# A change to a kernel

A Trainium2 kernel in Tile for eight cores. Each change is traced through the code before it is run; then its result is given, and at the end why.

## The inputs

From the reference program:

~~~python
D_MODEL = 1024
BATCH = 1
SEQ = 1024
DEPTH = 1
D_SSM = D_MODEL
SSM_GROUP = 16
N_SSM_GROUPS = D_SSM // SSM_GROUP
SSM_STATE = 64
DT_MIN = 1e-3
DT_MAX = 1e-1
D_CONV = D_MODEL
CONV_WIDTH = 31
D_FF = ((8 * D_MODEL // 3 + 127) // 128) * 128
FFN_RESIDUAL_SCALE = 0.5
D_IN_PROJ = D_SSM + 2 * D_CONV + 2 * D_MODEL
RMS_EPS = 1e-6
LN_EPS = 1e-5
kernel_name = "macaron_s5_conformer_gated_hybrid"
~~~

The reference program's inputs, by name, type and shape, before any split over the cores:

~~~text
x: bfloat16 [1, 1024, 1024]
norm_ffn1_g: bfloat16 [1, 1024]
w_ffn1_up: bfloat16 [1, 1024, 5632]
w_ffn1_down: bfloat16 [1, 2816, 1024]
norm_mix_g: bfloat16 [1, 1024]
w_in: bfloat16 [1, 1024, 5120]
ssm_a_re: bfloat16 [1, 64, 64]
ssm_a_im: bfloat16 [1, 64, 64]
ssm_log_dt: bfloat16 [1, 64]
ssm_b_re: bfloat16 [1, 64, 64, 16]
ssm_b_im: bfloat16 [1, 64, 64, 16]
ssm_c_re: bfloat16 [1, 64, 16, 64]
ssm_c_im: bfloat16 [1, 64, 16, 64]
ssm_d: bfloat16 [1, 1024]
w_ssm_glu: bfloat16 [1, 1024, 2048]
conv_dw_w: bfloat16 [1, 31, 1, 1024]
conv_dw_b: bfloat16 [1, 1024]
conv_ln_g: bfloat16 [1, 1024]
conv_ln_b: bfloat16 [1, 1024]
w_conv_pw: bfloat16 [1, 1024, 1024]
w_out: bfloat16 [1, 1024, 1024]
norm_ffn2_g: bfloat16 [1, 1024]
w_ffn2_up: bfloat16 [1, 1024, 5632]
w_ffn2_down: bfloat16 [1, 2816, 1024]
norm_final_g: bfloat16 [1024]
~~~

## The kernel

This version passes the check below. Parts that the changes do not touch are left out, as marked.

~~~python
import math
from contextlib import ExitStack
from concourse import bass, mybir
from concourse.libnrt import (
    PhysicalAddress,
    get_dma_mask_from_physical,
    logical_to_physical_core_id,
)
from concourse.masks import make_identity
BF = mybir.dt.bfloat16
F32 = mybir.dt.float32
ACT = mybir.ActivationFunctionType
OP = mybir.AluOpType
ALL = ("core_a", "core_b", "hbm")
D = 1024
DFF = 2816
HALF = DFF // 2
RMS_EPS = 1e-6
LN_EPS = 1e-5
HALVES = (slice(0, 512), slice(512, 1024))
LAST = (slice(0, 512), slice(512, 896), slice(896, 1024))
PIECES = (slice(0, 512), slice(512, 768), slice(768, 1024))
MAGIC = 12582912.0
TWO_PI = 6.283185
INV_2PI = 1.0 / (2.0 * math.pi)
C1 = 6.28125
C2 = 2.0 * math.pi - 6.28125
def input_shard_spec():
    return {
        "x": (None, ("core_a", "core_b"), None),
        "w_ffn1_down": (None, "hbm", None),
        "w_ffn2_down": (None, "hbm", None),
        "ssm_a_re": (None, ALL, None),
        "ssm_a_im": (None, ALL, None),
# ... lines 35 to 42 left out
    }
def phys_of(arm, r):
    base = arm.logical - arm.logical % 8
    return logical_to_physical_core_id(base + r, arm.node_id_4 & 1, trn_type="TRN2")
def kernel(tc, ins, outs):
    nc = tc.nc
    with (
        tc.sbuf_pool(name="ring", bufs=9) as ring,
        tc.sbuf_pool(name="const", bufs=1) as cp,
        tc.sbuf_pool(name="tmp", bufs=2) as tp,
        tc.psum_pool(name="ps", bufs=8) as pp,
    ):
        def ps(dtype=F32, n=512):
            return pp.tile([128, n], dtype, name="ps", tag="ps")
        with tc.manual_schedule():
            body(tc, nc, ins, outs[0], ring, cp, tp, ps)
def body(tc, nc, ins, out, ring, cp, tp, ps):
    V, S, G, T = nc.vector, nc.scalar, nc.gpsimd, nc.tensor
    groups = [list(range(8))]
    recv = cp.tile([128, D], F32, name="recv")
    h_all = cp.tile([128, 8, 8, 128], BF, name="h_all")
    y_all = cp.tile([128, 8, 128], BF, name="y_all")
    z_all = cp.tile([128, 8, 128], BF, name="z_all")
    x1 = cp.tile([128, D], F32, name="x1")
    junk = cp.tile([128, D], BF, name="junk")
    g1r = cp.tile([8, 128], BF, name="g1r")
    nc.sync.dma_start(out=g1r[:], in_=ins["norm_ffn1_g"][0].rearrange("(k p) -> k p", p=128))
    pid = nc.sync.partition_id()
    half = pid % 2
    xt = cp.tile([128, 2, D], BF, name="xt")
    hTp = cp.tile([128, D], BF, name="hTp")[:]
    tg = recv[:].bitcast(BF)
    xr = ins["x"][0]
    for i in range(2):
        nc.scalar.dma_start(out=xt[:, i, :], in_=xr[i * 128 : (i + 1) * 128, :])
    V.memset(junk[:, 0:512], 1.0)
    mhalf = cp.tile([128, 1], F32, name="mhalf")
    V.memset(mhalf[:], -0.5)
    dummy = cp.tile([128, 1], F32, name="dummy")
    ident = cp.tile([128, 128], BF, name="ident")
    make_identity(nc, ident[:])
    ident2 = cp.tile([128, 128], BF, name="ident2")
    V.tensor_scalar(ident2[:], ident[:], 2.0, None, op0=OP.mult)
    id32 = cp.tile([128, 32], BF, name="id32")
    V.tensor_tensor(out=id32[:], in0=ident[:, 0:32], in1=ident[:, 32:64], op=OP.add)
    V.tensor_tensor(out=id32[:], in0=id32[:], in1=ident[:, 64:96], op=OP.add)
    V.tensor_tensor(out=id32[:], in0=id32[:], in1=ident[:, 96:128], op=OP.add)
    def wtile():
        return ring.tile([128, 8 * 512], BF, name="w", tag="w")
    def cols(src2d, c0, n):
        return src2d[:, c0 if not isinstance(c0, int) else slice(c0, c0 + n)].rearrange("(k p) n -> p k n", p=128)
    def load_cols(src2d, c0, n):
        t = wtile()
        v = t[:, : 8 * n].rearrange("p (k n) -> p k n", k=8)
        nc.sync.dma_start(out=v, in_=cols(src2d, c0, n))
        return v
    def load_pair(src2d, c0, c1, n, nk):
        t = wtile()
        r = []
        for i, c in enumerate((c0, c1)):
            v = t[:, i * 8 * n : (i + 1) * 8 * n].rearrange("p (k n) -> p k n", k=8)
            for k in range(0, 8, 8 if i else nk):
                k1 = 8 if i else k + nk
                nc.sync.dma_start(out=v[:, k:k1], in_=cols(src2d[k * 128 : k1 * 128, :], c, n))
            r.append(v)
        return r
    def load_rows(src2d, k0, nk):
        t = wtile()
        v = t[:, : nk * D].rearrange("p (k n) -> p k n", k=nk)
        nc.sync.dma_start(out=v, in_=src2d[k0 * 128 : (k0 + nk) * 128, :].rearrange("(k p) n -> p k n", p=128))
        return v
# ... lines 114 to 116 left out
    sin["ldt"] = cp.tile([128, 8], BF, name="ldt")
    q.dma_start(out=sin["ldt"][:], in_=ins["ssm_log_dt"][0].partition_broadcast(128))
    arow = sin["arow"] = cp.tile([8, 4, 64], BF, name="arow")
    for i, nm in enumerate(("ssm_a_re", "ssm_a_im")):
        q.dma_start(out=arow[:, 2 * i, :], in_=ins[nm][0])
    cw = cp.tile([32, 128], BF, name="cw")
    lnr = cp.tile([24, 128], BF, name="lnr")
    nc.scalar.dma_start(out=cw[0:31, :], in_=ins["conv_dw_w"][0, :, 0, :])
    nc.scalar.dma_start(out=cw[31:32, :], in_=ins["conv_dw_b"][:, :])
    crow = sin["crow"] = cp.tile([128, 3, 64], BF, name="crow")
    S.activation(dummy[:], mhalf[:], ACT.Exp)
    hv = V.partition_id() % 2
    hpi = cp.tile([128, 1], F32, name="hpi")
    V.memset(hpi[:], math.pi / 2)
    onef = cp.tile([128, 128], F32, name="onef")
    V.memset(onef[:], 1.0)
    ones = cp.tile([128, 1], BF, name="ones")
    V.memset(ones[:], 1.0 / D)
    gate = cp.tile([1, 256], F32, name="gate")
    dummy2 = cp.tile([1, 64], F32, name="dummy2")
    def transpose_rows(src, n, nm):
        p = ps(BF, 1024)
        T.transpose(p[:, :n], src, ident[:n, :n])
        t = cp.tile([128, n], F32, name=nm)
        V.tensor_copy(t[:], p[:, :n])
        return t
    def rstd_of(parts, name):
        acc = None
        for p in parts:
            t = tp.tile([128, 1], F32, name="ms")
            if acc is None:
                V.tensor_scalar(t[:], p, 1.0 / D, RMS_EPS, op0=OP.mult, op1=OP.add)
            else:
                V.scalar_tensor_tensor(out=t[:], in0=p, scalar=1.0 / D, in1=acc[:], op0=OP.mult, op1=OP.add)
            acc = t
        r = cp.tile([128, 1], F32, name=name)
        G.tensor_tensor(out=r[:], in0=acc[:], in1=mhalf[:], op=OP.pow)
        return r
    def residual_norm(x, base, scale, psums, gb, name, hout, pieces=PIECES):
        xg = tp.tile([128, 512], F32, name="xg", tag="t2")
        sums, accs = [], []
        def mean(i):
            t = tp.tile([128, 1], F32, name="ms")
            if i:
                V.scalar_tensor_tensor(out=t[:], in0=sums[i][:], scalar=1.0 / D, in1=accs[-1][:], op0=OP.mult, op1=OP.add)
            else:
                V.tensor_scalar(t[:], sums[i][:], 1.0 / D, RMS_EPS, op0=OP.mult, op1=OP.add)
            accs.append(t)
        for i, (p, sl) in enumerate(zip(psums, pieces)):
            V.scalar_tensor_tensor(out=x[:, sl], in0=p[:, : sl.stop - sl.start], scalar=scale, in1=base[:, sl], op0=OP.mult, op1=OP.add)
            s1 = tp.tile([128, 1], F32, name="ss")
            S.activation(junk[:, sl], x[:, sl], ACT.Square, accum_out=s1[:])
            if i < 2:
                cs = slice(i * 512, i * 512 + 256)
                G.tensor_tensor(out=xg[:, i * 256 : (i + 1) * 256], in0=x[:, cs], in1=gb[:, cs], op=OP.mult)
            sums.append(s1)
            if i:
                mean(i - 1)
        r = cp.tile([128, 1], F32, name="rstd" + name)
        sd = tp.tile([128, 1], F32, name="ms")
        S.activation(sd[:], sums[2][:], ACT.Sqrt, scale=1.0 / D, bias=accs[-1][:])
        V.reciprocal(r[:], sd[:])
        for c in range(4):
            cs = slice(c * 256, (c + 1) * 256)
            if c % 2:
                V.scalar_tensor_tensor(out=hout[:, cs], in0=x[:, cs], scalar=r[:], in1=gb[:, cs], op0=OP.mult, op1=OP.mult)
            else:
                S.activation(hout[:, cs], xg[:, c * 128 : c * 128 + 256], ACT.Copy, scale=r[:])
    def transposed(src, dst):
        for h in range(2):
            p = ps(BF, 1024)
            for k in range(4):
                T.transpose(p[:, k * 128 : (k + 1) * 128], src[:, (h * 4 + k) * 128 : (h * 4 + k + 1) * 128], ident[:])
            o = dst[:, h * 4 : h * 4 + 4, :].rearrange("p k t -> p (k t)")
            if h:
                V.tensor_copy(o, p[:, :512])
            else:
                S.copy(o, p[:, :512])
    def to_partner(cc, src, dst, sem):
        for arm in tc.SwitchCoreId([mybir.EngineType.Pool], n=128):
            pd = phys_of(arm, arm.logical % 8 ^ 1)
            pa_ = PhysicalAddress.from_phys(pd)
            assert get_dma_mask_from_physical(arm.pa.phys, pd) == 0xFFFF
            cc.remote_dma_fused([
                bass.RemoteDMATransfer(
                    dma_engine_mask=0xFFFF,
                    srcs=[src],
                    dsts=[bass.Dst(dst(arm.logical) if callable(dst) else dst, rid=pa_.rid, pnc=pa_.pnc, write_sem=sem.sem)],
                )
            ])
    def rms_bcast(wp, dgr):
        p = ps()
        T.matmul(p[:, 0:256], lhsT=onef[:], rhs=dgr[:].rearrange("p a t -> p (a t)"), start=True, stop=True)
        rbc = wp.tile([128, 256], F32, name="rbc")
        V.tensor_copy(rbc[:], p[:, 0:256])
        return rbc
    def ffn_up(wu, hx, split, lead, rms, late, more=None, loaded=None):
        steps = []
        def load(c0):
            n = min(256, HALF - c0)
            steps.append((c0, n, load_pair(wu, bass.ds(half * HALF + c0, n), bass.ds(half * HALF + (DFF + c0), n), n, 4 if c0 == 0 else 8)))
        cuts = list(range(0, HALF, 256))
        for c0 in cuts[:3]:
            load(c0)
            if loaded:
                loaded(c0 // 256)
        def mms(ps2, step, toks):
            for p, wt in zip(ps2, step[2]):
                for tok in toks:
                    for i in range(step[1] // 128):
                        for k in range(8):
                            if tok is None:
                                o, r = p[:, i * 256 : (i + 1) * 256], hx[:, :, k, :]
                            else:
                                o, r = p[:, i * 256 + tok * 128 : i * 256 + (tok + 1) * 128], hx[:, tok, k, :]
                            T.matmul(o, lhsT=wt[:, k, i * 128 : (i + 1) * 128], rhs=r, start=k == 0, stop=k == 7)
        pending = []
        def finish_late():
            dsts, w, a, b = pending.pop(0)
            tok = lambda x, ts: x[:, : w * 256].rearrange("p (a t) -> p a t", a=w)[:, :, ts]
            for o, ts in dsts:
                V.tensor_tensor(out=o, in0=tok(a, ts), in1=tok(b, ts), op=OP.mult)
        def finish(ps2, step):
            w = step[1] // 128
            m = w * 256
            rb = rbc[:].unsqueeze(1).to_broadcast([128, w, 256])
            tok = lambda a: a.rearrange("p (a t) -> p a t", a=w)
            gt = tp.tile([128, 512], F32, name="gt", tag="t1")
            sg = tp.tile([128, 512], F32, name="sg", tag="t0")
            sr = tp.tile([128, 512], F32, name="sr", tag="t2")
# ... lines 247 to 254 left out
        first = [(ps(), ps()) for st in steps[: max(split, 1)]]
        def part(i, ks):
            for k in ks:
                for ps2, st in zip(first, steps):
                    for p, wt in zip(ps2, st[2]):
                        T.matmul(p[:, i * 256 : i * 256 + 128], lhsT=wt[:, k, i * 128 : (i + 1) * 128], rhs=hx[:, 0, k, :], start=k == 0, stop=k == 7)
        if split:
# ... lines 262 to 268 left out
            more()
            for c0 in cuts[3:]:
                load(c0)
            for ps2, st in zip(first, steps):
                mms(ps2, st, (1,))
        else:
            for c0 in cuts[3:]:
                load(c0)
            mms(first[0], steps[0], (0, 1))
        for st in steps[len(first) : lead]:
            first.append((ps(), ps()))
            mms(first[-1], st, (None,))
        rbc = rms()
        dst, hook = late()
        for ps2, st in zip(first, steps):
            finish(ps2, st)
        for st in steps[len(first) :]:
            ps2 = (ps(), ps())
            mms(ps2, st, (None,))
            finish(ps2, st)
        finish_late()
        yield
    def ffn_down(gT, wd, tok, pieces, cuts=(0, 11)):
        r = [ps() for sl in pieces]
        for k0, k1 in zip(cuts, cuts[1:]):
            for p, sl in zip(r, pieces):
                for k in range(k0, k1):
                    T.matmul(p[:, : sl.stop - sl.start], lhsT=gT(k)[:, tok * 128 : (tok + 1) * 128], rhs=wd[k // 4][:, k % 4, sl], start=k == 0, stop=k == 10)
        return r
    cc1 = tc.collective(replica_groups=groups, shared_outs=[recv[:], h_all[:], y_all[:], z_all[:], hTp], sems=6)
    wbs = ExitStack()
    with cc1 as cc:
        sems = cc.sems
        with tc.sbuf_pool(name="wa", bufs=1, reuse_waits="tile") as wp:
            h1T = wp.tile([128, 2, 8, 128], BF, name="h1T", tag="h1T")
            junk2 = wp.tile([128, D], BF, name="junk2", tag="sx")
            gen = ssm_constants(nc, sin, cp, wp, tp, ps, ident, hpi, ssm)
            p = ps()
            def warm(n):
                for i in range(n):
                    T.matmul(p[:], lhsT=junk[:, 0:128], rhs=junk[:, 0:512], start=True, stop=True)
            warm(6)
            g1c = transpose_rows(g1r[:], 8, "g1c")
            for i in range(2):
                pa, pb = ps(), ps()
                for k in range(8):
                    p = (pb if k // 4 else pa)[:, k % 4 * 128 : (k % 4 + 1) * 128]
                    T.matmul(p, lhsT=xt[:, i, k * 128 : (k + 1) * 128], rhs=ident[:], start=True, stop=True)
                for k in range(4):
                    S.activation(h1T[:, i, k, :], pa[:, k * 128 : (k + 1) * 128], ACT.Copy, scale=g1c[:, k : k + 1])
                V.tensor_tensor(
                    out=h1T[:, i, 4:8, :],
                    in0=pb[:].rearrange("p (k t) -> p k t", k=4),
                    in1=g1c[:, 4:8].unsqueeze(2).to_broadcast([128, 4, 128]),
                    op=OP.mult,
                )
            next(gen)
            cw4 = wp.tile([32, 4, 4, 32], BF, name="cw4")
            V.tensor_copy(cw4[:], cw[:].rearrange("k (b c) -> k b c", b=4).unsqueeze(2).to_broadcast([32, 4, 4, 32]))
            ssq = []
            for i in range(2):
                ss = tp.tile([128, 1], F32, name="ss")
                if i:
                    V.scalar_tensor_tensor(out=junk[:], in0=xt[:, i, :], scalar=1.0, in1=xt[:, i, :], op0=OP.mult, op1=OP.mult, accum_out=ss[:])
                else:
                    S.activation(junk2[:], xt[:, i, :], ACT.Square, accum_out=ss[:])
                ssq.append(ss)
            dsk = sin["dsk"] = wp.tile([128, 8, 16], BF, name="dsk")
            q.dma_start(out=dsk[:].rearrange("i g o -> i (g o)"), in_=ins["ssm_d"][0].partition_broadcast(128))
            sin["b"] = [wp.tile([128, 8, 16], BF, name="bA"), wp.tile([128, 8, 16], BF, name="bB")]
            def small_loads(step):
                if step == 1:
                    for i, nm in enumerate(("ssm_c_re", "ssm_c_im", "ssm_c_re")):
                        nc.sync.dma_start(out=crow[:, i, :], in_=ins[nm][0].rearrange("g o s -> (g o) s"))
                if step == 2:
                    with nc.allow_non_contiguous_dma(reason="small parameter"):
                        for t, nms in zip(sin["b"], (("ssm_b_re", "ssm_b_im"), ("ssm_b_im", "ssm_b_re"))):
                            for i, nm in enumerate(nms):
                                nc.sync.dma_start(out=t[i * 64 : (i + 1) * 64], in_=ins[nm][0].rearrange("g s i -> s g i"))
# ... lines 348 to 350 left out
            dgr1 = cp.tile([128, 2, 128], F32, name="dgr1", tag="dgr")
            for i, nm in enumerate(("conv_ln_g", "conv_ln_b", "norm_ffn2_g")):
                q.dma_start(out=lnr[i * 8 : i * 8 + 8, :], in_=rows8(nm))
            wcol = cp.tile([128, 4, 36], BF, name="wcol")
            cb4 = cp.tile([128, 4], F32, name="cb4")
            def taps():
                p = ps(BF, 1024)
                for b in range(4):
                    T.transpose(p[:, b * 32 : (b + 1) * 32], cw4[:, b].rearrange("k r c -> k (r c)"), ident[:32, :32])
                pv = p[:, :128].rearrange("p (b k) -> p b k", b=4)
                G.memset(wcol[:], 0.0)
                for r in range(4):
                    sl = slice(32 * r, 32 * r + 32)
                    S.copy(wcol[sl, :, r + 2 : r + 33], pv[sl, :, 0:31])
                S.copy(cb4[:], pv[:, :, 31])
            def rms1():
                for i in range(2):
                    V.tensor_scalar(dgr1[:, i, :], ident[:], rst[i][:], None, op0=OP.mult)
                r = rms_bcast(wp, dgr1)
                taps()
                next(gen)
                return r
            gmb = cp.tile([128, D], BF, name="gmb", tag="gb")
            def hook(i):
                if i == 3:
                    q.dma_start(out=gmb[:], in_=ins["norm_mix_g"][0].partition_broadcast(128))
                if i == 0:
                    next(gen)
                if i < 4:
                    next(gen)
            g1t = [wp.tile([128, 2 if i < 5 else 1, 256], BF, name="g1t%d" % i) for i in range(6)]
            g1T = lambda k: g1t[k // 2][:, k % 2, :]
            def g1_dst(a, w):
                t = g1t[a // 2]
                return [(t[:, :w, bass.ds(hv * 128, 128)], slice(0, 128)), (t[:, :w, bass.ds(128 - hv * 128, 128)], slice(128, 256))]
            for _ in ffn_up(ins["w_ffn1_up"][0], h1T, 0, 1, rms1, lambda: (g1_dst, hook), None, small_loads):
                pass
            wd = [load_rows(ins["w_ffn1_down"][0], k0, min(4, 11 - k0)) for k0 in (0, 4, 8)]
            win = ins["w_in"][0]
            gate_cols = lambda c: load_cols(win, bass.ds(half * D + (3 * D + c * 512), 512), 512)
            wgate = [gate_cols(0)]
            for i in range(2):
                next(gen)
            S.activation(dummy[:], onef[:, 0:1], ACT.Sqrt)
            pa, pb = ffn_down(g1T, wd, 1, HALVES, (0, 8, 11))
            send = wp.tile([128, D], F32, name="send", tag="sx")
            for sl, p in zip(HALVES, (pa, pb)):
                S.activation(send[:, sl], p[:], ACT.Copy, scale=0.5)
            to_partner(cc, send[:], recv[:], sems[0])
            G.memset(gate[:, 0:64], 0.0)
            V.tensor_copy(x1[:], xt[:].rearrange("p a d -> p (a d)")[:, bass.ds(hv * D, D)])
            cc.wait_inc(sems[0], 16, acquire=[recv[:]])
            nc.sync.dma_start(out=dummy2[:], in_=gate[:, 0:64])
            wgate.append(gate_cols(1))
            wuv = wtile()[:, : 8 * 384].rearrange("p (k s n) -> p k s n", k=8, s=3)
            for s in (0, 2, 1):
                nc.sync.dma_start(out=wuv[:, :, s, :], in_=win[:, bass.ds(pid * 128 + s * D, 128)].rearrange("(k p) n -> p k n", p=128))
            wgl = ins["w_ssm_glu"][0]
            wglu = []
            def later_weights():
                nc.sync.dma_start(out=dummy2[:], in_=gate[:, 64:128])
                wglu.extend([load_cols(wgl, o, 512) for o in (D, 0, D + 512, 512)])
            pcs = ffn_down(g1T, wd, 0, PIECES)
            for sl, eng in zip(HALVES, (V, G)):
                eng.tensor_tensor(out=x1[:, sl], in0=recv[:, sl], in1=x1[:, sl], op=OP.add)
            hb = cp.tile([128, D], BF, name="hb", tag="hb")
            residual_norm(x1, x1, 0.5, pcs, gmb, "m", hb)
            next(gen)
            hT = cp.tile([128, 8, 128], BF, name="hT")
            transposed(hb, hT)
            to_partner(cc, hT[:].rearrange("p k t -> p (k t)"), hTp, sems[4])
            inc = cc.remote_dma_broadcast_einops(
                h_all[:].rearrange("p r k t -> p r (k t)"), hT[:].rearrange("p k t -> p (k t)"), remote_sem=sems[1], repeat="R p f -> S p R f"
            )
            G.memset(gate[:, 64:128], 0.0)
            later_weights()
            next(gen)
            dgw = cp.tile([128, 4, 36, 32], BF, name="dgw")
            def dgw_block(b):
                G.tensor_tensor(
                    out=dgw[:, b],
                    in0=id32[:].unsqueeze(1).to_broadcast([128, 36, 32]),
                    in1=wcol[:, b].unsqueeze(2).to_broadcast([128, 36, 32]),
                    op=OP.mult,
                )
            dgw_block(0)
            cc.wait_inc(sems[4], 16, acquire=[hTp])
            dgw_block(1)
            cc.wait_inc(sems[1], inc, acquire=[h_all[:]])
            dgw_block(2)
            dgw_block(3)
        wp = wbs.enter_context(tc.sbuf_pool(name="wb", bufs=1, reuse_waits="tile"))
        tgs = [wp.tile([128, D], BF, name="tg%d" % i) for i in range(2)]
        for src, t in zip((hT[:], hTp.rearrange("p (k t) -> p k t", k=8)), tgs):
            for c in range(2):
                p = ps()
                for k in range(8):
                    T.matmul(p[:], lhsT=src[:, k, :], rhs=wgate[c][:, k, :], start=k == 0, stop=k == 7)
                S.activation(t[:, c * 512 : (c + 1) * 512], p[:], ACT.Tanh, scale=0.5)
        nc.sync.dma_start(out=tg[:, bass.ds(half * D, D)], in_=tgs[0][:])
        to_partner(cc, tgs[1][:], lambda r: tg[:, r % 2 * D : (r % 2 + 1) * D], sems[5])
        lnc = transpose_rows(lnr[:], 24, "lnc")
        S.activation(dummy[:], mhalf[:], ACT.Gelu_apprx_tanh)
        zb = wp.tile([128, 4, 256], BF, name="zb")
        z4 = wp.tile([128, 4, 264], BF, name="z4")
        wc = wp.tile([128, 8, 129], BF, name="wc")
        ws = wp.tile([128, 8, 129], BF, name="ws")
# ... lines 458 to 460 left out
        u = wp.tile([128, 8, 8, 16], BF, name="u", tag="c2")
        uT = wp.tile([128, 128, 8], BF, name="uT", tag="d2")
        U = wp.tile([128, 8, 128], BF, name="U", tag="e2")
        def project(p, s, h, k0=0, k1=8):
            for k in range(k0, k1):
                T.matmul(p[:], lhsT=wuv[:, k, s, :], rhs=h_all[:, h * 4 : h * 4 + 4, k, :], start=k == 0, stop=k == 7)
        def gate_in(h, pg, pv):
            th = tp.tile([128, 512], F32, name="th", tag="t0")
            S.activation(th[:], pg[:], ACT.Tanh, scale=0.5)
            yield
            V.scalar_tensor_tensor(
# ... lines 472 to 479 left out
        def phase_copies(h, eng):
            for b in range(4):
                for r in range(4):
                    o = z4[32 * (3 - r) : 32 * (3 - r) + 32, b, 8 + h * 128 : 8 + (h + 1) * 128]
                    eng(o, zb[32 * b : 32 * b + 32, r, h * 128 : (h + 1) * 128])
# ... lines 485 to 513 left out
        zsc = wp.tile([128, 8, 128], F32, name="zsc", tag="a4")
        wsc = wp.tile([128, 8, 128], F32, name="wsc", tag="b4")
# ... lines 516 to 526 left out
        def rotate(h):
            gs = halves[h]
            t1 = tp.tile([128, 512], F32, name="t1")
            t2 = tp.tile([128, 512], F32, name="t2", tag="t2")
            V.tensor_tensor(out=t1[:], in0=pV[h][0][:], in1=fl(ssm["cos"][:, gs]), op=OP.mult)
            V.tensor_tensor(out=t2[:], in0=pV[h][1][:], in1=fl(ssm["sin"][:, gs]), op=OP.mult)
            G.tensor_tensor(out=fl(zsc[:, gs]), in0=t1[:], in1=t2[:], op=OP.add)
        def scan(h):
            gs = halves[h]
            V.tensor_tensor_scan(out=fl(wsc[:, gs]), data0=fl(ssm["dec"][:, gs]), data1=fl(zsc[:, gs]), initial=0.0, op0=OP.mult, op1=OP.add)
        def unrotate(h, t, m, eng):
            gs = halves[h]
            eng.tensor_tensor(out=t[:, gs, 1:129], in0=wsc[:, gs], in1=ssm[m][:, gs], op=OP.mult)
# ... lines 540 to 558 left out
        zc4 = wp.tile([128, 4, 256], BF, name="zc4")
        zc = wp.tile([128, 8, 4, 32], BF, name="zc")
        def conv(b):
            p = ps()
            for e in range(9):
                T.matmul(
                    p[:, 0:256],
                    lhsT=dgw[:, b, 4 * e : 4 * e + 4, :].rearrange("p r c -> p (r c)"),
                    rhs=z4[:, b, e : e + 256],
                    start=e == 0,
                    stop=e == 8,
                )
            V.tensor_scalar(zc4[:, b, :], p[:, 0:256], 0.5, cb4[:, b : b + 1], op0=OP.mult, op1=OP.add)
            for r in range(4):
                o = zc[32 * b : 32 * b + 32, :, 3 - r, :]
                i = zc4[32 * r : 32 * r + 32, b, :].rearrange("p (s t) -> p s t", s=8)
                (V.tensor_copy, V.tensor_copy, S.copy, G.tensor_copy)[r](o, i)
        yg = wp.tile([128, 8, 8, 16], BF, name="yg")
        yT = wp.tile([128, 8, 16, 8], BF, name="yT")
        def ssm_out(h):
            p = ps()
            for g4 in range(4):
                g = h * 4 + g4
                o = p[:, g4 * 128 : (g4 + 1) * 128]
                T.matmul(o, lhsT=U[:, g, :], rhs=ssm["T"][:, g, :], start=True, stop=False)
                T.matmul(o, lhsT=wc[:, g, 0:128], rhs=ssm["C"][:, g, :], start=False, stop=False)
                T.matmul(o, lhsT=ws[:, g, 0:128], rhs=ssm["Cx"][:, g, :], start=False, stop=True)
            S.activation(yg[:, :, h * 4 : h * 4 + 4, :], p[:].rearrange("c (g j o) -> c j g o", g=4, j=8), ACT.Gelu_apprx_tanh)
# ... lines 587 to 590 left out
        for j in range(8):
            T.transpose(yp[:, j * 128 : (j + 1) * 128], yg[:, j].rearrange("c g o -> c (g o)"), ident[:])
        for jh in range(2):
            o = yT[:, :, :, jh * 4 : jh * 4 + 4].rearrange("p r c j -> p j (r c)")
            i = yp[:, jh * 512 : jh * 512 + 512].rearrange("p (j c) -> p j c", j=4)
            if jh:
                V.tensor_copy(o, i)
            else:
                S.copy(o, i)
        inc_y = cc.remote_dma_broadcast_einops(y_all[:], yT[:].rearrange("p r c j -> p r (c j)"), remote_sem=sems[2], rearrange="R p S f -> S p R f")
        conv(1)
        conv(2)
        conv(3)
        S.activation(dummy[:], mhalf[:], ACT.Silu)
        inc_z = cc.remote_dma_broadcast_einops(z_all[:], zc[:].rearrange("p s r t -> p s (r t)"), remote_sem=sems[3], rearrange="R p S f -> S p R f")
        G.memset(gate[:, 128:192], 0.0)
        cc.wait_inc(sems[5], 16, acquire=[recv[:]])
        cc.wait_inc(sems[2], inc_y, acquire=[y_all[:]])
        cc.wait_inc(sems[3], inc_z, acquire=[z_all[:]])
    f_all = h_all[:].rearrange("p r k t -> p r (k t)")
    h2T = cp.tile([128, 2, 8, 128], BF, name="h2T", tag="xt")
    dg2 = cp.tile([128, 2, 128], F32, name="dg2")
    with tc.collective(replica_groups=groups, shared_outs=[h_all[:], h2T[:, 1], dg2[:, 1, :], recv[:]], sems=7) as cc:
        sems = cc.sems
        with wbs:
            def ln_stats():
                z2 = wp.tile([128, 8, 128], BF, name="z2", tag="c2")
                V.tensor_tensor(out=z2[:], in0=z_all[:], in1=z_all[:], op=OP.mult)
                pm = ps()
                for i, src in enumerate((z_all, z2)):
                    for k in range(8):
                        T.matmul(pm[:, i : i + 1], lhsT=src[:, k, :], rhs=ones[:], start=k == 0, stop=k == 7)
                mu = wp.tile([128, 2], F32, name="mu")
                V.tensor_copy(mu[:], pm[:, 0:2])
                var = wp.tile([128, 1], F32, name="var")
                V.tensor_tensor(out=var[:], in0=mu[:, 0:1], in1=mu[:, 0:1], op=OP.mult)
                V.tensor_tensor(out=var[:], in0=mu[:, 1:2], in1=var[:], op=OP.subtract)
                V.tensor_scalar(var[:], var[:], 0.0, LN_EPS, op0=OP.max, op1=OP.add)
                rs = wp.tile([128, 1], F32, name="rs")
                G.tensor_tensor(out=rs[:], in0=var[:], in1=mhalf[:], op=OP.pow)
                dgr = cp.tile([128, 2, 128], F32, name="dgr", tag="dgr")
                V.tensor_scalar(dgr[:, 0, :], ident[:], mu[:, 0:1], None, op0=OP.mult)
                V.tensor_scalar(dgr[:, 1, :], ident[:], rs[:], None, op0=OP.mult)
                return dgr
            zn = wp.tile([128, 8, 128], F32, name="zn", tag="b4")
            zm = wp.tile([128, 8, 128], F32, name="zm", tag="a4")
            zs = wp.tile([128, 8, 128], BF, name="zs", tag="d2")
            def layer_norm(dgr):
                pb = ps()
                T.matmul(pb[:, 0:256], lhsT=onef[:], rhs=dgr[:].rearrange("p a t -> p (a t)"), start=True, stop=True)
                bc = lambda a: a.unsqueeze(1).to_broadcast([128, 4, 128])
                for h in range(2):
                    ks = slice(h * 4, h * 4 + 4)
                    V.tensor_tensor(out=zm[:, ks], in0=z_all[:, ks], in1=bc(pb[:, 0:128]), op=OP.subtract)
                    V.tensor_tensor(out=zn[:, ks], in0=zm[:, ks], in1=bc(pb[:, 128:256]), op=OP.mult)
                    for k in range(h * 4, h * 4 + 4):
                        S.activation(
                            zs[:, k, :].rearrange("p (t r) -> p r t", r=4),
                            zn[:, k, :].rearrange("p (r t) -> p r t", r=4),
                            ACT.Silu,
                            scale=lnc[:, k : k + 1],
                            bias=lnc[:, 8 + k : 9 + k],
                        )
            ya = wp.tile([128, D], BF, name="ya")
# ... lines 655 to 657 left out
            def glu(i):
                p = ps()
                for k in range(8):
                    T.matmul(p[:], lhsT=y_all[:, k, :], rhs=wglu[i][:, k, :], start=k == 0, stop=k == 7)
                return p
            def glu_gate(pg):
                th = tp.tile([128, 512], F32, name="th", tag="t0")
                S.activation(th[:], pg[:], ACT.Tanh, scale=0.5)
                return th
            def glu_out(c, th, pv):
                cs = slice(c * 512, (c + 1) * 512)
                t1 = tp.tile([128, 512], F32, name="t1")
                V.scalar_tensor_tensor(out=t1[:], in0=th[:], scalar=1.0, in1=pv[:], op0=OP.add, op1=OP.mult)
                V.scalar_tensor_tensor(out=ya[:, cs], in0=tg[:, cs], scalar=1.0, in1=t1[:], op0=OP.add, op1=OP.mult)
# ... lines 672 to 678 left out
            yb = wp.tile([128, D], BF, name="yb", tag="e2")
            mT = wp.tile([128, 8, 128], BF, name="mT")
            pp2 = [ps() for sl in PIECES]
            def pointwise(c, kh):
                sl = PIECES[c]
                a = sl.start % 512
                for k in range(kh * 4, kh * 4 + 4):
                    T.matmul(pp2[c][:, : sl.stop - sl.start], lhsT=zs[:, k, :], rhs=wpw[sl.start // 512][:, k, a : a + sl.stop - sl.start], start=k == 0, stop=k == 7)
            def mix(c):
                sl = PIECES[c]
                V.scalar_tensor_tensor(out=yb[:, sl], in0=tg[:, D + sl.start : D + sl.stop], scalar=1.0, in1=pp2[c][:, : sl.stop - sl.start], op0=OP.add, op1=OP.mult)
            def mix_T(c):
                k0, k1 = PIECES[c].start // 128, PIECES[c].stop // 128
                p = ps()
                for k in range(k0, k1):
                    ks = slice(k * 128, (k + 1) * 128)
                    o = p[:, (k - k0) * 128 : (k - k0 + 1) * 128]
                    T.matmul(o, lhsT=ya[:, ks], rhs=ident[:], start=True, stop=False)
                    T.matmul(o, lhsT=yb[:, ks], rhs=ident2[:], start=False, stop=True)
                o = mT[:, k0:k1, :].rearrange("p k t -> p (k t)")
                (S.copy if c == 0 else V.tensor_copy)(o, p[:, : (k1 - k0) * 128])
# ... lines 700 to 709 left out
            po = [ps(), ps()]
            def out_proj(kh, c, ks=None):
                for k in ks or range(kh * 4, kh * 4 + 4):
                    T.matmul(po[c][:], lhsT=mT[:, k, :], rhs=wo[c][:, k, :], start=k == 0, stop=k == 7)
# ... lines 714 to 717 left out
            x2b = cp.tile([128, D], BF, name="x2b", tag="hb")
            ss = []
            pt = [ps(BF, 1024), ps(BF, 1024)]
            def x2(c):
                sl = slice(c * 256, c * 256 + 256)
                a = c % 2 * 256
                V.scalar_tensor_tensor(out=x2b[:, sl], in0=po[c // 2][:, a : a + 256], scalar=0.25, in1=x1[:, sl], op0=OP.mult, op1=OP.add)
            def x2_T(c):
# ... lines 726 to 728 left out
                if c == 3:
                    V.tensor_tensor(
                        out=h2T[:, 0, 6:8, :],
                        in0=p.rearrange("p (k t) -> p k t", k=2),
                        in1=lnc[:, 22:24].unsqueeze(2).to_broadcast([128, 2, 128]),
                        op=OP.mult,
                    )
                else:
                    for k in range(2):
                        S.activation(h2T[:, 0, c * 2 + k, :], p[:, k * 128 : (k + 1) * 128], ACT.Copy, scale=lnc[:, 16 + c * 2 + k : 17 + c * 2 + k])
            def square(i):
                s1 = tp.tile([128, 1], F32, name="ss")
                S.activation(junk[:, HALVES[i]], x2b[:, HALVES[i]], ACT.Square, accum_out=s1[:])
                ss.append(s1[:])
            x2(0)
            x2(1)
# ... lines 745 to 747 left out
            x2_T(1)
            late2 = {}
            up2 = ffn_up(ins["w_ffn2_up"][0], h2T, 2, 2, lambda: rms_bcast(late2["wp"], dg2), lambda: (late2["dst"], lambda i: None), lambda: nc.sync.dma_start(out=dummy2[:], in_=gate[:, 192:256]))
            next(up2)
            x2(2)
# ... lines 753 to 758 left out
            next(up2)
            to_partner(cc, h2T[:, 0].rearrange("p k t -> p (k t)"), h2T[:, 1].rearrange("p k t -> p (k t)"), sems[0])
            G.memset(gate[:, 192:256], 0.0)
            for i, p in enumerate(po):
                sl = slice(i * 512, (i + 1) * 512)
                V.scalar_tensor_tensor(out=x1[:, sl], in0=p[:], scalar=0.25, in1=x1[:, sl], op0=OP.mult, op1=OP.add)
            r2 = rstd_of(ss, "rstdf")
            V.tensor_scalar(dg2[:, 0, :], ident[:], r2[:], None, op0=OP.mult)
            to_partner(cc, dg2[:, 0, :], dg2[:, 1, :], sems[1])
            gfb = cp.tile([128, D], BF, name="gfb", tag="gb")
            q.dma_start(out=gfb[:], in_=ins["norm_final_g"][:].partition_broadcast(128))
            cc.wait_inc(sems[0], 16, acquire=[h2T[:, 1]])
            cc.wait_inc(sems[1], 16, acquire=[dg2[:, 1, :]])
        with tc.sbuf_pool(name="wc", bufs=1, reuse_waits="tile") as wp:
            g2T = wp.tile([128, 11, 256], BF, name="g2T")
            late2.update(wp=wp, dst=lambda a, w: [(g2T[:, a : a + w, :], slice(0, 256))])
            next(up2)
            S.activation(dummy[:], onef[:, 0:1], ACT.Sqrt)
            nc.sync.dma_start(out=dummy2[:], in_=dg2[0:1, 1, 0:64])
            wd = [load_rows(ins["w_ffn2_down"][0], k0, min(4, 11 - k0)) for k0 in (0, 4, 8)]
            pa, pb = ffn_down(lambda k: g2T[:, k, :], wd, 1, HALVES)
            send = wp.tile([128, D], F32, name="send")
            S.copy(send[:, 0:512], pa[:])
            V.tensor_copy(send[:, 512:1024], pb[:])
            to_partner(cc, send[:], recv[:], sems[2])
            cc.wait_inc(sems[2], 16, acquire=[recv[:]])
            pcs = ffn_down(lambda k: g2T[:, k, :], wd, 0, LAST)
            V.scalar_tensor_tensor(out=x1[:], in0=recv[:], scalar=0.5, in1=x1[:], op0=OP.mult, op1=OP.add)
            fo = wp.tile([128, D], BF, name="fo")
            residual_norm(x1, x1, 0.5, pcs, gfb, "z", fo, LAST)
            orow = out[0].rearrange("(r p) d -> p r d", p=128)
            nc.sync.dma_start(out=orow[:, 0, :], in_=fo[:])
            cuts = [slice(i * 256, (i + 1) * 256) for i in range(4)]
            for i, cs in enumerate(cuts):
                for arm in tc.SwitchCoreId([mybir.EngineType.Pool], n=128):
                    me = arm.logical % 8
                    if me and i == 0:
                        pd = phys_of(arm, 0)
                        pa_ = PhysicalAddress.from_phys(pd)
                        m = get_dma_mask_from_physical(arm.pa.phys, pd)
                        for c, sem in zip(cuts, sems[3:]):
                            cc.remote_dma_fused([
                                bass.RemoteDMATransfer(
                                    dma_engine_mask=m,
                                    srcs=[fo[:, c]],
                                    dsts=[bass.Dst(f_all[:, me, c], rid=pa_.rid, pnc=pa_.pnc, write_sem=sem.sem)],
                                )
                            ])
                    elif me == 0:
                        n = sum(bin(get_dma_mask_from_physical(phys_of(arm, r), arm.pa.phys)).count("1") for r in range(1, 8))
                        cc.wait_inc(sems[3 + i], n, acquire=[f_all[:, :, cs]])
                nc.sync.dma_start(out=orow[:, 1:8, cs], in_=f_all[:, 1:8, cs])
def ssm_constants(nc, sin, cp, wp, tp, ps, ident, hpi, res):
    V, S, G, T = nc.vector, nc.scalar, nc.gpsimd, nc.tensor
    n = [0]
    def small(shape, dtype=F32, pool=None):
        n[0] += 1
        return (pool or wp).tile(shape, dtype, name="sc%d" % n[0])
    mul = lambda o, a, b: V.tensor_tensor(out=o, in0=a, in1=b, op=OP.mult)
    add = lambda o, a, b: V.tensor_tensor(out=o, in0=a, in1=b, op=OP.add)
    sub = lambda o, a, b: V.tensor_tensor(out=o, in0=a, in1=b, op=OP.subtract)
    arow, ldt = sin["arow"], sin["ldt"]
    dt = small([128, 8])
# ... lines 822 to 829 left out
    NP = 17
# ... lines 831 to 838 left out
    V.tensor_copy(kf[:], ki[:])
    kb = kf[:].unsqueeze(2).to_broadcast([128, NP, 8])
    lam = small([128, 8])
    mul(lam[:], dt[:], ar)
    pl = small([128, NP, 8])
    mul(pl[:], kb, lam[:].unsqueeze(1).to_broadcast([128, NP, 8]))
    mag = small([128, NP, 8])
    S.activation(mag[:], pl[:], ACT.Exp)
# ... lines 847 to 853 left out
    V.scalar_tensor_tensor(out=red[:], in0=rn[:], scalar=-C1, in1=th[:], op0=OP.mult, op1=OP.add)
    V.scalar_tensor_tensor(out=red[:], in0=rn[:], scalar=-C2, in1=red[:], op0=OP.mult, op1=OP.add)
# ... lines 856 to 863 left out
    yield
    def sincos(x, shape, eng, st, ct):
        t = small(shape)
        eng.tensor_scalar(t[:], x, MAGIC, MAGIC, op0=OP.add, op1=OP.subtract)
        eng.tensor_tensor(out=x, in0=x, in1=t[:], op=OP.subtract)
        S.activation(st, x, ACT.Sin, scale=TWO_PI)
        V.scalar_tensor_tensor(out=t[:], in0=x, scalar=-1.0, in1=x, op0=OP.mult, op1=OP.max)
        S.activation(ct, t[:], ACT.Sin, scale=-TWO_PI, bias=hpi[:])
    sn = small([128, NP, 8])
    cs = small([128, NP, 8])
# ... lines 874 to 896 left out
    ph = wp.tile([128, 8, 128], F32, name="ph", tag="sx")
    res["cos"] = small([128, 8, 128], F32, cp)
    turn = res["sin"] = small([128, 8, 128], F32, cp)
    def phases(gs):
        for g in gs:
            S.activation(ph[:, g], cf[:], ACT.Copy, scale=f8[:, g : g + 1])
            S.activation(turn[:, g], cf[:], ACT.Identity, scale=f8[:, g : g + 1], bias=magic[:])
# ... lines 904 to 928 left out
    def pw(a, j0, nj):
        return a[:, j0 : j0 + nj, :].rearrange("p j g -> p g j").unsqueeze(3).to_broadcast([128, 8, nj, 16])
    def vv(a, nj):
        return a[:].unsqueeze(2).to_broadcast([128, 8, nj, 16])
    def begin(p1, x, p2, y, j0, nj):
        w1 = wp.tile([128, 8, 9, 16], F32, name="w1", tag="w1")
        w2 = wp.tile([128, 8, 9, 16], F32, name="w2", tag="w2")
        G.tensor_tensor(out=w2[:, :, :nj], in0=pw(p2, j0, nj), in1=vv(y, nj), op=OP.mult)
        mul(w1[:, :, :nj], pw(p1, j0, nj), vv(x, nj))
        return w1[:, :, :nj], w2[:, :, :nj]
# ... lines 939 to 959 left out
    V.scalar_tensor_tensor(out=turn[:], in0=turn[:], scalar=MAGIC, in1=ph[:], op0=OP.subtract, op1=OP.subtract)
# ... lines 961 to 986 left out
    for nm, src in (("B", Bs), ("Bx", Bxs)):
# ... lines 988 to 1005 left out
~~~

## The check

Each version is built for the chip and then run in the instruction-level simulator with its race detector on. The run must end, and the outputs must be finite and agree with the reference within bounds. A version can fail by a data race, a semaphore race, a deadlock, NaN or inf, wrong values, a read of memory that it has not written, or a refusal by the build. The simulator fills memory that was never written with NaN and refuses most reads of bytes that still belong to an earlier tile. Tile gives a tile its slot at its first write; tiles of one tag take their slots in the order in which the code first writes them, while other ready work may be reordered; a deadlock over slots is found when the kernel is built.

## Change 1, to the kernel above

~~~diff
--- before.py
+++ after.py
@@ -18,7 +18,8 @@
 RMS_EPS = 1e-6
 LN_EPS = 1e-5
 HALVES = (slice(0, 512), slice(512, 1024))
-LAST = (slice(0, 512), slice(512, 896), slice(896, 1024))
+HC = 512
+LAST = (slice(0, 384), slice(384, 512))
 PIECES = (slice(0, 512), slice(512, 768), slice(768, 1024))
 MAGIC = 12582912.0
 TWO_PI = 6.283185
@@ -60,7 +61,9 @@
     V, S, G, T = nc.vector, nc.scalar, nc.gpsimd, nc.tensor
     groups = [list(range(8))]
     recv = cp.tile([128, D], F32, name="recv")
-    h_all = cp.tile([128, 8, 8, 128], BF, name="h_all")
+    hbuf = cp.tile([128, 8, 2 * (HC + 4)], BF, name="hbuf")
+    h_all = hbuf[:, :, 0:D].rearrange("p r (k t) -> p r k t", k=8)
+    f_all = hbuf[:].rearrange("p r (s c) -> p r s c", s=2)
     y_all = cp.tile([128, 8, 128], BF, name="y_all")
     z_all = cp.tile([128, 8, 128], BF, name="z_all")
     x1 = cp.tile([128, D], F32, name="x1")
@@ -200,7 +203,7 @@
             cc.remote_dma_fused([
                 bass.RemoteDMATransfer(
                     dma_engine_mask=0xFFFF,
-                    srcs=[src],
+                    srcs=[src(arm.logical) if callable(src) else src],
                     dsts=[bass.Dst(dst(arm.logical) if callable(dst) else dst, rid=pa_.rid, pnc=pa_.pnc, write_sem=sem.sem)],
                 )
             ])
@@ -295,7 +298,7 @@
                 for k in range(k0, k1):
                     T.matmul(p[:, : sl.stop - sl.start], lhsT=gT(k)[:, tok * 128 : (tok + 1) * 128], rhs=wd[k // 4][:, k % 4, sl], start=k == 0, stop=k == 10)
         return r
-    cc1 = tc.collective(replica_groups=groups, shared_outs=[recv[:], h_all[:], y_all[:], z_all[:], hTp], sems=6)
+    cc1 = tc.collective(replica_groups=groups, shared_outs=[recv[:], hbuf[:], y_all[:], z_all[:], hTp], sems=6)
     wbs = ExitStack()
     with cc1 as cc:
         sems = cc.sems
@@ -420,7 +423,7 @@
             transposed(hb, hT)
             to_partner(cc, hT[:].rearrange("p k t -> p (k t)"), hTp, sems[4])
             inc = cc.remote_dma_broadcast_einops(
-                h_all[:].rearrange("p r k t -> p r (k t)"), hT[:].rearrange("p k t -> p (k t)"), remote_sem=sems[1], repeat="R p f -> S p R f"
+                hbuf[:, :, 0:D], hT[:].rearrange("p k t -> p (k t)"), remote_sem=sems[1], repeat="R p f -> S p R f"
             )
             G.memset(gate[:, 64:128], 0.0)
             later_weights()
@@ -436,7 +439,7 @@
             dgw_block(0)
             cc.wait_inc(sems[4], 16, acquire=[hTp])
             dgw_block(1)
-            cc.wait_inc(sems[1], inc, acquire=[h_all[:]])
+            cc.wait_inc(sems[1], inc, acquire=[hbuf[:]])
             dgw_block(2)
             dgw_block(3)
         wp = wbs.enter_context(tc.sbuf_pool(name="wb", bufs=1, reuse_waits="tile"))
@@ -607,10 +610,10 @@
         cc.wait_inc(sems[5], 16, acquire=[recv[:]])
         cc.wait_inc(sems[2], inc_y, acquire=[y_all[:]])
         cc.wait_inc(sems[3], inc_z, acquire=[z_all[:]])
-    f_all = h_all[:].rearrange("p r k t -> p r (k t)")
+    xp = z_all[:].rearrange("p r t -> p (r t)").bitcast(F32)
     h2T = cp.tile([128, 2, 8, 128], BF, name="h2T", tag="xt")
     dg2 = cp.tile([128, 2, 128], F32, name="dg2")
-    with tc.collective(replica_groups=groups, shared_outs=[h_all[:], h2T[:, 1], dg2[:, 1, :], recv[:]], sems=7) as cc:
+    with tc.collective(replica_groups=groups, shared_outs=[hbuf[:, 1:8, :], h2T[:, 1], dg2[:, 1, :], recv[:], xp], sems=7) as cc:
         sems = cc.sems
         with wbs:
             def ln_stats():
@@ -765,49 +768,105 @@
             r2 = rstd_of(ss, "rstdf")
             V.tensor_scalar(dg2[:, 0, :], ident[:], r2[:], None, op0=OP.mult)
             to_partner(cc, dg2[:, 0, :], dg2[:, 1, :], sems[1])
-            gfb = cp.tile([128, D], BF, name="gfb", tag="gb")
-            q.dma_start(out=gfb[:], in_=ins["norm_final_g"][:].partition_broadcast(128))
             cc.wait_inc(sems[0], 16, acquire=[h2T[:, 1]])
             cc.wait_inc(sems[1], 16, acquire=[dg2[:, 1, :]])
+            def half_cols(r, other):
+                o = (r + other) % 2 * HC
+                return slice(o, o + HC)
+            to_partner(cc, lambda r: x1[:, half_cols(r, 1)], xp, sems[4])
+            cc.wait_inc(sems[4], 16, acquire=[xp])
         with tc.sbuf_pool(name="wc", bufs=1, reuse_waits="tile") as wp:
-            g2T = wp.tile([128, 11, 256], BF, name="g2T")
-            late2.update(wp=wp, dst=lambda a, w: [(g2T[:, a : a + w, :], slice(0, 256))])
+            g2t = [wp.tile([128, 2 if i < 5 else 1, 256], BF, name="g2t%d" % i) for i in range(6)]
+            def g2_dst(a, w):
+                t = g2t[a // 2]
+                return [(t[:, :w, bass.ds(hv * 128, 128)], slice(0, 128)), (t[:, :w, bass.ds(128 - hv * 128, 128)], slice(128, 256))]
+            late2.update(wp=wp, dst=g2_dst)
             next(up2)
             S.activation(dummy[:], onef[:, 0:1], ACT.Sqrt)
+            gfb = cp.tile([128, D], BF, name="gfb", tag="gb")
             nc.sync.dma_start(out=dummy2[:], in_=dg2[0:1, 1, 0:64])
-            wd = [load_rows(ins["w_ffn2_down"][0], k0, min(4, 11 - k0)) for k0 in (0, 4, 8)]
-            pa, pb = ffn_down(lambda k: g2T[:, k, :], wd, 1, HALVES)
-            send = wp.tile([128, D], F32, name="send")
-            S.copy(send[:, 0:512], pa[:])
-            V.tensor_copy(send[:, 512:1024], pb[:])
-            to_partner(cc, send[:], recv[:], sems[2])
-            cc.wait_inc(sems[2], 16, acquire=[recv[:]])
-            pcs = ffn_down(lambda k: g2T[:, k, :], wd, 0, LAST)
-            V.scalar_tensor_tensor(out=x1[:], in0=recv[:], scalar=0.5, in1=x1[:], op0=OP.mult, op1=OP.add)
-            fo = wp.tile([128, D], BF, name="fo")
-            residual_norm(x1, x1, 0.5, pcs, gfb, "z", fo, LAST)
-            orow = out[0].rearrange("(r p) d -> p r d", p=128)
-            nc.sync.dma_start(out=orow[:, 0, :], in_=fo[:])
-            cuts = [slice(i * 256, (i + 1) * 256) for i in range(4)]
-            for i, cs in enumerate(cuts):
+            wd = [wtile()[:, : nk * D].rearrange("p (k n) -> p k n", k=nk) for nk in (4, 4, 3)]
+            for other in (1, 0):
+                for i, v in enumerate(wd):
+                    nk = v.shape[1]
+                    c = bass.ds(HC - half * HC, HC) if other else bass.ds(half * HC, HC)
+                    nc.sync.dma_start(
+                        out=v[:, :, other * HC : (other + 1) * HC],
+                        in_=ins["w_ffn2_down"][0][i * 512 : i * 512 + nk * 128, c].rearrange("(k p) n -> p k n", p=128),
+                    )
+            nc.sync.dma_start(out=gfb[:, 0:HC], in_=ins["norm_final_g"][bass.ds(half * HC, HC)].partition_broadcast(128))
+            xs = wp.tile([128, 2, HC], F32, name="xs")
+            xf = xs[:].rearrange("p s c -> p (s c)")
+            V.tensor_copy(xf[:, bass.ds(hv * HC, HC)], x1[:, bass.ds(hv * HC, HC)])
+            V.tensor_copy(xf[:, bass.ds(HC - hv * HC, HC)], xp)
+            def down(p, st, sl, ks):
+                for k in ks:
+                    T.matmul(p[:, : sl.stop - sl.start], lhsT=g2t[k // 2][:, k % 2, st * 128 : (st + 1) * 128], rhs=wd[k // 4][:, k % 4, sl], start=k == 0, stop=k == 10)
+            send = wp.tile([128, 2, HC], F32, name="send")
+            pso = [ps(), ps()]
+            rest = slice(HC, 2 * HC)
+            for ks in (range(8), range(8, 11)):
+                for st in range(2):
+                    down(pso[st], st, rest, ks)
+            for st in range(2):
+                S.activation(send[:, st], pso[st][:], ACT.Copy, scale=0.5)
+                to_partner(cc, send[:, st], recv[:, st * HC : (st + 1) * HC], sems[2 + st])
+            def own(st):
+                pq = []
+                for sl in LAST:
+                    pq.append(ps())
+                    down(pq[-1], st, sl, range(11))
+                cc.wait_inc(sems[2 + st], 16, acquire=[recv[:, st * HC : (st + 1) * HC]])
+                V.tensor_tensor(out=xs[:, st], in0=recv[:, st * HC : (st + 1) * HC], in1=xs[:, st], op=OP.add)
+                for i, (p, sl) in enumerate(zip(pq, LAST)):
+                    V.scalar_tensor_tensor(out=xs[:, st, sl], in0=p[:, : sl.stop - sl.start], scalar=0.5, in1=xs[:, st, sl], op0=OP.mult, op1=OP.add)
+                    S.activation(junk[:, sl], xs[:, st, sl], ACT.Square, accum_out=f_all[:, 0, st, HC + 2 * i : HC + 2 * i + 2].bitcast(F32))
+                    V.tensor_tensor(out=f_all[:, 0, st, sl], in0=xs[:, st, sl], in1=gfb[:, sl], op=OP.mult)
+            def gather(send_st, wait_st):
                 for arm in tc.SwitchCoreId([mybir.EngineType.Pool], n=128):
                     me = arm.logical % 8
-                    if me and i == 0:
+                    if me and send_st is not None:
                         pd = phys_of(arm, 0)
                         pa_ = PhysicalAddress.from_phys(pd)
-                        m = get_dma_mask_from_physical(arm.pa.phys, pd)
-                        for c, sem in zip(cuts, sems[3:]):
-                            cc.remote_dma_fused([
-                                bass.RemoteDMATransfer(
-                                    dma_engine_mask=m,
-                                    srcs=[fo[:, c]],
-                                    dsts=[bass.Dst(f_all[:, me, c], rid=pa_.rid, pnc=pa_.pnc, write_sem=sem.sem)],
-                                )
-                            ])
-                    elif me == 0:
+                        cc.remote_dma_fused([
+                            bass.RemoteDMATransfer(
+                                dma_engine_mask=get_dma_mask_from_physical(arm.pa.phys, pd),
+                                srcs=[f_all[:, 0, send_st, :]],
+                                dsts=[bass.Dst(f_all[:, me, send_st, :], rid=pa_.rid, pnc=pa_.pnc, write_sem=sems[5 + send_st].sem)],
+                            )
+                        ])
+                    elif me == 0 and wait_st is not None:
                         n = sum(bin(get_dma_mask_from_physical(phys_of(arm, r), arm.pa.phys)).count("1") for r in range(1, 8))
-                        cc.wait_inc(sems[3 + i], n, acquire=[f_all[:, :, cs]])
-                nc.sync.dma_start(out=orow[:, 1:8, cs], in_=f_all[:, 1:8, cs])
+                        cc.wait_inc(sems[5 + wait_st], n, acquire=[f_all[:, 1:8, wait_st, :]])
+            orow = out[0].rearrange("(q s t) (h c) -> t q s h c", s=2, t=128, h=2)
+            def result(st):
+                ss = f_all[:, :, st, HC : HC + 4].bitcast(F32)
+                s8 = wp.tile([128, 8], F32, name="s8", tag="s8")
+                V.tensor_tensor(out=s8[:].unsqueeze(2), in0=ss[:, :, 0:1], in1=ss[:, :, 1:2], op=OP.add)
+                s2 = s8[:].rearrange("p (q h) -> p q h", h=2)
+                s4 = wp.tile([128, 4], F32, name="s4", tag="s4")
+                V.tensor_tensor(out=s4[:].unsqueeze(2), in0=s2[:, :, 0:1], in1=s2[:, :, 1:2], op=OP.add)
+                sd = wp.tile([128, 4], F32, name="sd", tag="sd")
+                S.activation(sd[:], s4[:], ACT.Sqrt, scale=1.0 / D, bias=epst[:])
+                r = wp.tile([128, 4], F32, name="r4", tag="r4")
+                V.reciprocal(r[:], sd[:])
+                for q4 in range(4):
+                    o = f_all[:, 2 * q4 : 2 * q4 + 2, st, 0:HC]
+                    if q4 == 2:
+                        S.activation(o, o, ACT.Copy, scale=r[:, q4 : q4 + 1])
+                    else:
+                        V.tensor_scalar(o, o, r[:, q4 : q4 + 1], None, op0=OP.mult)
+                for q4 in (0, 1, 3, 2):
+                    nc.sync.dma_start(out=orow[:, q4, st], in_=f_all[:, 2 * q4 : 2 * q4 + 2, st, 0:HC])
+            epst = wp.tile([128, 1], F32, name="epst")
+            V.memset(epst[:], RMS_EPS)
+            own(0)
+            gather(0, None)
+            own(1)
+            gather(1, 0)
+            result(0)
+            gather(None, 1)
+            result(1)
 def ssm_constants(nc, sin, cp, wp, tp, ps, ident, hpi, res):
     V, S, G, T = nc.vector, nc.scalar, nc.gpsimd, nc.tensor
     n = [0]
~~~

### Trace

1. Hunks in order.
 - Constants: `HC = 512`; `LAST` becomes two pieces, 384 and 128 wide.
 - `h_all` becomes a view, columns 0:1024, of `hbuf` [128, 8, 1032] BF. `f_all` views the same tile as [128, 8, 2, 516].
 - `to_partner` accepts a callable `src`.
 - `shared_outs`, the broadcast destination and the acquire of `sems[1]` now name `hbuf`.
 - `xp` is `z_all` seen as [128, 512] F32. The second collective shares `hbuf[:, 1:8, :]` and `xp`.
 - `gfb` is loaded later, half its width; x1's other half goes to the partner through `sems[4]`.
 - The FFN2 tail is rewritten: `g2t`, `wd` in column halves, `xs`, `send`, `own`, `gather`, `result`.

2. Layout of `hbuf`. One row is 1032 bf16, 2064 bytes, a multiple of 4. In `f_all`, s=0 covers columns 0..515 and s=1 covers 516..1031. The statistics `HC : HC + 4` are columns 512..515 for s=0 and 1028..1031 for s=1. Byte offsets 1024 and 2056 are multiples of 4, so the F32 bitcast is aligned. The growth is 128 bytes per partition.

3. Does the partner's write to `xp` hit `z_all` while it is still read? A partner issues `to_partner(cc, lambda r: x1[:, half_cols(r, 1)], xp, sems[4])` after `cc.wait_inc(sems[0], 16, acquire=[h2T[:, 1]])`. That semaphore is raised by this core's send of `h2T[:, 0]`, whose data depend on `mT`, `zs`, `zm` and the statistics, hence on all printed reads of `z_all`. Those reads are therefore over.

4. Is `recv` free when partial sums arrive? `tg` aliases it; `glu_out` and `mix` read it to make `ya` and `yb`, which feed the same `h2T` send. The partner sends its partial sums after its wait on `sems[0]`. The chain of step 3 covers it.

5. Semaphores. The collective has seven: 0 (h2T), 1 (dg2), 2 and 3 (partials), 4 (x1), 5 and 6 (gather). Each is waited on once, and each partner send has mask 0xFFFF, giving 16. The gather count sums the mask bits over r = 1..7, one send per st, as each sender issues one transfer. No two uses share a semaphore.

6. Column and token bookkeeping. For core 3, half = 1: it sends x1 columns 0:512 and keeps 512:1024. Its partner, core 2, owns 0:512. `xf[:, bass.ds(hv * HC, HC)]` puts core 3's own tokens in slot 1 and `xp` in slot 0. `g2_dst` places own tokens at hv*128 = 128. `wd` holds own columns at 0:512 and the other half at 512:1024, and `rest` selects the latter. The weight half for other=1 is `HC - half * HC` = 0, which is right. `gfb[:, 0:HC]` holds columns 512:1024. The numbers agree on both cores.

7. PSUM. `pso` takes two banks, each `own` takes two more, from eight. Pieces 384 and 128 wide fit one bank each. `V.scalar_tensor_tensor` has one PSUM input. The two accumulation groups in `pso` lie in separate tiles, so one group's `start` does not clear the other's bits; the Trainium skill's PSUM text says the zero region is the output's own bank and quadrants.

8. Bytes read by `result(0)` on core 0. Row 0 comes from `own(0)`: `accum_out=f_all[:, 0, st, HC + 2 * i : HC + 2 * i + 2].bitcast(F32)` for i = 0, 1 fills columns 512..515. Rows 1..7 come from `dsts=[bass.Dst(f_all[:, me, send_st, :], ...)]`, 516 columns, awaited in `gather(1, 0)`. For q=0 the four numbers of rows 0 and 1 sum to a true sum of squares. Core 0 is sound.

9. Bytes read by `result(0)` on core 3. `result` stands outside the `SwitchCoreId` arms, so all eight cores run it. Nobody sends to core 3's rows 1..7 in the second collective: every gather destination is core 0, via `phys_of(arm, 0)`. What do columns 512..515 of these rows hold? They hold h from the broadcast into `hbuf[:, :, 0:D]`: elements k=4, t=0..3 in bf16.
 Read as F32, two neighbouring bf16 make one number whose sign, exponent and leading mantissa are those of the odd element. `hb` is a normalised activation times a gain, with both signs among 128 partitions and seven rows. The added pairs are no sums of squares and are negative in many places.

10. Where does that go? `S.activation(sd[:], s4[:], ACT.Sqrt, scale=1.0 / D, bias=epst[:])` adds only 1e-6, so a sum of -1 gives Sqrt of about -0.00098. That is NaN. If the run went on, `V.reciprocal` would keep it, `V.tensor_scalar(o, o, r...)` would spread it over 1024 elements of a partition, and the sync DMA would write it to that core's `out`. In the version before, cores 1 to 7 copied finite leftover h into `out`; no root was taken of it.

11. `result(1)` on core 3. Columns 1028..1031 of rows 1..7 lie beyond `0:D`; neither the broadcast nor any local instruction writes them, and no printed memset covers `hbuf`. The acquire of `hbuf[:]` writes no data. These bytes are the simulator's NaN. This is a read of never-written memory, later than step 10 on the same Vector queue.

12. In-place scaling against the send. On core 3, `gather(0, None)` reads `f_all[:, 0, 0, :]` by DMA and `result(0)` rewrites `f_all[:, 0:2, 0, 0:HC]`. Is the send's read finished? Tile tracks write-after-read through its accesses; how it records a remote send inside an arm is not printed. The question stays open and carries little weight.

13. Weighing. The main path on core 0 is consistent, and the reuse of `z_all` is ordered. The certain fault is that cores 1 to 7 normalise with statistics they do not have: first a root of negative leftovers, then unwritten bytes. Neither depends on the schedule. It goes unnoticed only if no check watches those cores. The forecast is a NaN first met in `result(0)`; the unwritten read in `result(1)` is the next candidate.

Verdict before the run: it produces NaN or inf (chance of passing: 24 in 100).

### Result

The version failed with a data race.

~~~text
concourse.bass_interp.WorkerRaceCondition: Worker process crashed during simulation: 1 (exit code 1), 4 (exit code 1), 6 (exit code 1), 7 (exit code 1)
Worker 1 raised bass_rust.RaceCondition: Multi-core race on z_all_111: prior op issued by core 0, current op issued by core 1 (detected on core 0)
WRITE(z_all_111) without proper synchronization with prior op READ(z_all_111) which is core 0 PE instruction #1160, but this WRITE is only synchronized with core 0 PE instructions through #1127.
Prior Instruction I-4165 :  PE Ldweights wait:S[DMAHOSTGEN2_88]>=32 in=[dt.bfloat16@z_all_111_set:[[1024, 128], [1, 128]]] tile_size=(128, 128) tile_position=(0, 0)  layer=timed_kernel
Current Instruction I-2207 :  PL RemoteDMAHostgenTriggerAnt wait:S[monotonic_255]>=R[Pool_monotonic_255_cnt] out=[dt.float32@z_all_111_set:[[512, 128], [1, 512]]] in=[dt.float32@x1_112_set:[[1024, 128], [1, 512]]] local_sem_update=SyncUpdate(sync_type='semaphore', id=131, ant_name='DMAHOSTGEN2_88', update_mode='sem-add-imm', update_value=16, update_reg=None) dma_engine_masks=[65535] alu_ops=[0] n_srcs=[1] n_dsts=[1] dst_core_ids=[4] dst_routing_ids=[0] dst_write_sems=[103] dst_write_sem_names=['collective_2_88'] src_core_ids=[256] src_read_sems=[256] src_read_sem_names=['']  layer=timed_kernel
Prior Instruction Traceback:
File "kernel.py", line 59, in kernel
body(tc, nc, ins, outs[0], ring, cp, tp, ps)
File "kernel.py", line 677, in body
dgr = ln_stats()
File "kernel.py", line 625, in ln_stats
T.matmul(pm[:, i : i + 1], lhsT=src[:, k, :], rhs=ones[:], start=k == 0, stop=k == 7)
Current Instruction Traceback:
File "kernel.py", line 59, in kernel
body(tc, nc, ins, outs[0], ring, cp, tp, ps)
~~~

## Trying a fix

Core 1's Pool send, source `x1`, writes `z_all` on core 0 through `xp`. Core 0's PE instruction #1160, a load of `z_all` in `ln_stats`, is not ordered before it; only PE work through #1127 is. The change put `to_partner(cc, lambda r: x1[:, half_cols(r, 1)], xp, sems[4])` after `cc.wait_inc(sems[0], 16, acquire=[h2T[:, 1]])`, but that wait executes nothing by default. It holds readers of `h2T[:, 1]`, and this send reads only local `x1`. A repair must hold the send until the partner's `h2T` arrives, whose data follow all its `z_all` reads. Blocking the `sems[0]` wait does this without a new semaphore. The partial sums read `g2t`, made from received `h2T`, so those sends are already held.

~~~diff
--- before.py
+++ after.py
@@ -769,5 +769,5 @@
             V.tensor_scalar(dg2[:, 0, :], ident[:], r2[:], None, op0=OP.mult)
             to_partner(cc, dg2[:, 0, :], dg2[:, 1, :], sems[1])
-            cc.wait_inc(sems[0], 16, acquire=[h2T[:, 1]])
+            cc.wait_inc(sems[0], 16, acquire=[h2T[:, 1]], block_collective=True)
             cc.wait_inc(sems[1], 16, acquire=[dg2[:, 1, :]])
             def half_cols(r, other):
~~~

The Pool wait puts the `x1` send behind the partner's `h2T` send, and thereby behind the `z_all` reads by PE and Vector. Both cores issue `h2T` and `dg2` before they block, so no cycle of waits forms; all counts stay as they were. The main remaining risk is a fault that the race hid: on cores 1 to 7, `result` takes roots of leftovers and reads unwritten statistics columns. That keeps the chance moderate. Chance of passing: 58 in 100.

The patched version produced NaN or inf.

~~~text
concourse.bass_interp.WorkerFailure: Worker process crashed during simulation: 5 (exit code 1)
Worker 5 raised bass_rust.NonfiniteError: hbuf_109 has 1 nan elements, 0.0015140503875968993%
~~~

### A second try, on top of the first

The first try's race is gone; a fault that it hid now shows. On worker 5, `hbuf` has 1 nan element. The printed share, 0.00151%, is one in 66048, or 128 times 516: exactly the source `f_all[:, 0, send_st, :]` of `gather`. Its last four bf16 columns are two F32 sums, and a sum's low half can spell a bf16 NaN. Sending the same 516 columns as 258 F32 words cures this: a word's exponent comes from its finite upper half. The check would next meet steps 9 to 11. On cores 1 to 7 nobody fills rows 1 to 7, so `result(0)` roots leftovers and `result(1)` reads unwritten columns 1024 to 1031. A memset of those rows before the second collective, after the reads of `h_all`, supplies finite values and precedes every gather.

~~~diff
--- before.py
+++ after.py
@@ -612,4 +612,5 @@
         cc.wait_inc(sems[3], inc_z, acquire=[z_all[:]])
     xp = z_all[:].rearrange("p r t -> p (r t)").bitcast(F32)
+    V.memset(hbuf[:, 1:8, :], 0.0)
     h2T = cp.tile([128, 2, 8, 128], BF, name="h2T", tag="xt")
     dg2 = cp.tile([128, 2, 128], F32, name="dg2")
@@ -832,6 +833,6 @@
                             bass.RemoteDMATransfer(
                                 dma_engine_mask=get_dma_mask_from_physical(arm.pa.phys, pd),
-                                srcs=[f_all[:, 0, send_st, :]],
-                                dsts=[bass.Dst(f_all[:, me, send_st, :], rid=pa_.rid, pnc=pa_.pnc, write_sem=sems[5 + send_st].sem)],
+                                srcs=[f_all[:, 0, send_st, :].bitcast(F32)],
+                                dsts=[bass.Dst(f_all[:, me, send_st, :].bitcast(F32), rid=pa_.rid, pnc=pa_.pnc, write_sem=sems[5 + send_st].sem)],
                             )
                         ])
~~~

Both ends of the gather stay 1032 bytes per partition, start on 4-byte boundaries and keep their masks, so no count moves. With zeroed rows, cores 1 to 7 take roots of at least 1e-6 and scale zeros; core 0's rows are overwritten by the gathers. No space is added. The risk is that the local memset and the peers' writes are not ordered at the collective's entry, or that a later tail fault shows. Passing is likelier than not. Chance of passing: 76 in 100.

The patched version passed the check.

The last run confirms the two tries together; the two hunks of the last try were not run apart, and nothing was run on a chip. The first try's "must" is too strong: blocking the `sems[1]` wait would also hold the send, since the data of the partner's `dg2` send follow its `z_all` reads too. The blocking wait cures the race. The bitcast moves the same bytes, so it only changes how the check reads them. The memset really supplies steps 9 to 11's bytes, and rewrites more than they need. "scale zeros" is false for q4 = 0: row 0 holds `own`'s results.

## Why change 1 failed

The deciding rule is the tool's meaning of `wait_inc`: by default it executes nothing and gates later accesses to its acquired buffers. Before the change nothing wrote `z_all` in the second collective, so its late reads needed no such gate.

The second rule is that a transfer is tested for finite values in the dtype of its view. The old gather sent `fo`, which is all bf16; the new one sends F32 statistics behind bf16 data.

On a chip only the checker objects as far as anything shown goes: core 1 sends after its own whole mixing stage, and nothing printed shows core 0 that late, though no wait excludes it.

The trace in hindsight. Step 3 went wrong. It says the partner issues the send "after `cc.wait_inc(sems[0], 16, acquire=[h2T[:, 1]])`" and concludes "Those reads are therefore over". Program order was taken for a wait. Step 13 repeats the false conclusion when it says that "the reuse of `z_all` is ordered". The acquire list was the evidence: neither `x1` nor `xp` is in it, and no Pool instruction between it and the send reads `h2T[:, 1]` or `dg2[:, 1, :]`.

Step 4 borrows the same reasoning, but its result stands for another reason: the partial sums come from matmuls that read the partner's `h2T[:, 1]`, so their data do wait.

Steps 2 and 8 check the alignment and the arrival of the F32 statistics, but not the dtype in which `gather` sends them. That was the fault behind the race. Step 13's forecast of a NaN "first met in `result(0)`" was therefore false: after the race, the check stopped at the gathered columns.

Steps 9 to 11 describe a third fault, on cores 1 to 7. No run reported it, since the other two came first; the patched version no longer has it. Step 11 also undercounts: columns 1024 to 1027, which are data columns 508 to 511 of s=1, lie beyond `0:D` too, so the unwritten bytes begin there and not at 1028.

To carry over. When a change sends into a peer's buffer that was read earlier, check that the send's own operands, or an instruction ahead of it on its queue, wait for something that is ordered after those reads. A `wait_inc` standing above the send need not be that wait; it is if it blocks the collective or acquires a buffer that the send's data, or a Pool instruction between it and the send, depend on. When two dtypes share a buffer, check every view that reads it.
